# A change to a kernel

A Trainium2 kernel in Tile. Each change is traced through the code before it is run; then its result is given, and at the end why.

## The inputs

From the reference program:

~~~python
D_MODEL = 2048
BATCH = 1
SEQ = 256
DEPTH = 2
N_MIXERS = 2
N_HEADS = 8
HEAD_DIM_QK = 128
HEAD_DIM_V = 256
Q_BLOCK = 128
D_RNN = D_MODEL
N_RNN_BLOCKS = 8
RNN_BLOCK = D_RNN // N_RNN_BLOCKS
CONV_WIDTH = 4
RG_C = 8.0
D_FF = 4 * D_MODEL
D_PLE = 256
N_ATTN = (DEPTH + 1) // 2
N_REC = DEPTH // 2
EPS = 1e-6
kernel_name = 'hybrid_diffattn_rglru_sqrelu_ple'
_drawn_inputs = setup_inputs
def setup_inputs(seed: int = 0) -> dict:
    key = jax.random.key(seed)
    ks = jax.random.split(key, 32)
    f32 = jnp.float32
    D, H, DK, DV = D_MODEL, N_HEADS, HEAD_DIM_QK, HEAD_DIM_V
    def nrm(k, shape, scale):
        return jax.random.normal(k, shape, f32) * scale
    def gain(k, shape):
        return 1.0 + 0.05 * jax.random.normal(k, shape, f32)
    a_c = jax.random.uniform(ks[20], (N_REC, D_RNN), f32, 0.9, 0.999)
    s = a_c ** (1.0 / RG_C)
    lam_rec = jnp.log(s) - jnp.log1p(-s)
    return {
        'x': jax.random.normal(ks[0], (BATCH, SEQ, D), f32),
        'p': jax.random.normal(ks[1], (DEPTH, BATCH, SEQ, D_PLE), f32),
        'g_mix': gain(ks[2], (DEPTH, D)),
        'g_mlp': gain(ks[3], (DEPTH, D)),
        'g_ple': gain(ks[4], (DEPTH, D)),
        'w_qkv': nrm(ks[5], (N_ATTN, D, 4 * H * DK + H * DV), D ** -0.5),
        'g_q': gain(ks[6], (N_ATTN, DK)),
        'g_k': gain(ks[7], (N_ATTN, DK)),
        'lam_q1': nrm(ks[8], (N_ATTN, DK), 0.1),
        'lam_k1': nrm(ks[9], (N_ATTN, DK), 0.1),
        'lam_q2': nrm(ks[10], (N_ATTN, DK), 0.1),
        'lam_k2': nrm(ks[11], (N_ATTN, DK), 0.1),
        'g_sub': gain(ks[12], (N_ATTN, DV)),
        'w_o_attn': nrm(ks[13], (N_ATTN, H * DV, D), (H * DV) ** -0.5),
        'w_in_rec': nrm(ks[14], (N_REC, D, 2 * D_RNN), D ** -0.5),
        'conv_w': nrm(ks[15], (N_REC, CONV_WIDTH, D_RNN), CONV_WIDTH ** -0.5),
        'conv_b': nrm(ks[16], (N_REC, D_RNN), 0.01),
        'w_gate_a': nrm(ks[17], (N_REC, N_RNN_BLOCKS, RNN_BLOCK, RNN_BLOCK), RNN_BLOCK ** -0.5),
        'b_gate_a': nrm(ks[18], (N_REC, D_RNN), 0.01),
        'w_gate_x': nrm(ks[19], (N_REC, N_RNN_BLOCKS, RNN_BLOCK, RNN_BLOCK), RNN_BLOCK ** -0.5),
        'b_gate_x': nrm(ks[21], (N_REC, D_RNN), 0.01),
        'lam_rec': lam_rec,
        'w_o_rec': nrm(ks[22], (N_REC, D_RNN, D), D_RNN ** -0.5),
        'w_up': nrm(ks[23], (DEPTH, D, D_FF), D ** -0.5),
        'w_down': nrm(ks[24], (DEPTH, D_FF, D), D_FF ** -0.5),
        'w_ple_proj': nrm(ks[25], (DEPTH, D_PLE, D), D_PLE ** -0.5),
        'w_ple_gate': nrm(ks[26], (DEPTH, D, D), D ** -0.5),
    }
def setup_inputs(seed=0):
    import zlib
    import numpy as np
    out = dict(_drawn_inputs(seed))
    spreads = {}
    factors = {'g_ple': 7.817, 'conv_b': 4.552, 'b_gate_a': 64.0, 'b_gate_x': 30.094}
    for name, (base, spread) in spreads.items():
        noise = np.random.default_rng([zlib.crc32(name.encode()), seed]).standard_normal(out[name].shape)
        drawn = base * np.exp(spread * noise) if base else spread * noise
        out[name] = __import__('jax').numpy.asarray(drawn.astype(out[name].dtype))
    for name, factor in factors.items():
        out[name] = (out[name] * factor).astype(out[name].dtype)
    return out
~~~

## The kernel

This version passes the check below. Parts that the changes do not touch are left out, as marked.

~~~python
import math
from contextlib import ExitStack
import concourse.bass as bass
import concourse.tile as tile
from concourse import mybir
from concourse.masks import make_identity
from concourse._compat import with_exitstack
F32 = mybir.dt.float32
F32R = mybir.dt.float32r
AF = mybir.ActivationFunctionType
ALU = mybir.AluOpType
AX = mybir.AxisListType
ENG = mybir.EngineType
PSUM = bass.MemoryType.PSUM
P = 128
D = 2048
SEQ = 256
NT = SEQ // P
NH = 8
DK = 128
DV = 256
DFF = 4 * D
DPLE = 256
NB = 512
EPS = 1e-6
KT_D = D // P
KC = 4
SK = 2
W_RAW = 3
W_SPLIT = 4
GW_AT = 2
GELU_C = math.sqrt(2.0 / math.pi)
NEG = -3.0e38
# ... lines 34 to 40 stand in the diff
class Sub:
    own, blocks, form = None, None, None
    def __init__(self, chunk, k0):
        self.chunk, self.k0, self.hi, self.lo = chunk, k0, None, None
class Group:
    def __init__(self, w, k0, nk, n0, lhs, evict, flip=False):
        self.lhs, self.evict, self.nk, self.flip, self.subs, self.pre = lhs, evict, nk, flip, [], {}
        for c in range(0, nk, KC):
            n = min(KC, nk - c)
            r0 = (k0 + c) * P
            src = w[r0 : r0 + n * P, n0 : n0 + NB].rearrange("(c p) n -> p c n", p=P)
            ch = Chunk(src, n)
# ... lines 53 to 62 stand in the diff
        self.seven, self.hi, self.lo = seven, hi, lo
    def lhs(self, kt, t):
        return self.form(kt // 2, ((X11, X12), (X21, X22))[t][kt % 2])
    def form(self, j, f):
# ... lines 67 to 90 stand in the diff
                    s.blocks, s.form = bl, i
                    self.subs.append(s)
                    self.what.append((b, i, None))
            else:
                for n in range(2):
                    for j in range(BT // SK):
                        self.subs.append(Sub(bl.chunks[n], j * SK))
                        self.what.append((b, None, (n, j)))
        self.first, self.last = {}, {}
        for i, (_, form, nj) in enumerate(self.what):
# ... lines 101 to 107 stand in the diff
    def products(self, i, s):
        b, form, nj = self.what[i]
        x, out = self.hid[b], []
        if nj is None:
            _, f, k = FORMS[form]
            for j in range(2):
                out.append((k,) + x.form(j, f) + (s.hi[:, j], s.lo[:, j]))
        else:
            n, j = nj
            for t in range(NT):
                for kk in range(SK):
                    out.append((self.plain(n)[t],) + x.lhs(2 * j + kk, t) + (s.hi[:, kk], s.lo[:, kk]))
        res = []
        for n, o in enumerate(out):
            k = o[0]
            same = [m for m, q in enumerate(out) if q[0] == k]
            res.append(o + (self.first[k] == i and n == same[0], self.last[k] == i and n == same[-1]))
        return res
@with_exitstack
def trunk_kernel(ctx: ExitStack, tc, a, out):
    nc = tc.nc
    cp = ctx.enter_context(tc.tile_pool(name="cp", bufs=1))
    wraw = ctx.enter_context(tc.tile_pool(name="wraw", bufs=W_RAW))
    wsp = ctx.enter_context(tc.tile_pool(name="wsp", bufs=W_SPLIT))
# ... lines 132 to 138 stand in the diff
        return wk.tile(shape, dtype, tag="t2", name="t2", bufs=3)
    def t1(shape, dtype=F32):
        return wk.tile(shape, dtype, tag="t1", name="t1", bufs=3)
    def big(shape, dtype=F32):
        return wk.tile(shape, dtype, tag="big", name="big", bufs=4)
    sm = ctx.enter_context(tc.tile_pool(name="sm", bufs=4))
    ps_acc = ctx.enter_context(tc.tile_pool(name="ps_acc", bufs=6, space=PSUM))
    ps_tp = ctx.enter_context(tc.tile_pool(name="ps_tp", bufs=2, space=PSUM))
    def psum(shape):
        return ps_acc.tile(shape, F32, tag="acc", name="acc")
    x = a["x"][0]
    p = a["p"]
    o_v = out[0].rearrange("(t p) d -> p t d", p=P)
    state = {"tick": 0}
    pending = []
    def defer(delay, fn):
        pending.append((state["tick"] + delay, len(pending), fn))
# ... lines 156 to 176 left out
    def load_rows(rows, names, queue=nc.gpsimd):
        at = 0
        for nm in names:
            v = vec_rows(a[nm]) if nm != "conv_w" else vec_rows(a[nm][0])
            queue.dma_start(rows[at : at + v.shape[0]], v)
            at += v.shape[0]
        return at
    def columns(rows, cols):
        n = cols.shape[1]
        tp = ps_tp.tile([P, NB], F32, name="tp")
        nc.tensor.transpose(tp[:, :n], rows[:n], ident[:n, :n])
        nc.vector.tensor_copy(cols, tp[:, :n])
    G_MIX, G_MLP, G_PLE = 0, 32, 64
# ... lines 190 to 194 left out
    warm = sm.tile([P, 8], F32, name="warm", bufs=1)
# ... lines 196 to 219 left out
        for i, nm in enumerate(("lam_q1", "lam_k1", "lam_q2", "lam_k2")):
# ... lines 221 to 240 left out
    def softplus_setup():
        def t(nm):
            return sm.tile([P, 16], F32, name=nm, bufs=1)
        neg, ab, u, s, s2, acc, ser = (t("sf" + c) for c in "nausqce")
# ... lines 245 to 251 left out
        nc.vector.tensor_scalar(acc, s2, 1.0 / 19, 1.0 / 17, op0=ALU.mult, op1=ALU.add)
        for d in (15, 13, 11, 9, 7, 5, 3, 1):
            nc.vector.tensor_tensor(acc, acc, s2, op=ALU.mult)
            nc.vector.tensor_scalar_add(acc, acc, 1.0 / d)
        nc.vector.scalar_tensor_tensor(ser, in0=acc, scalar=2.0, in1=s, op0=ALU.mult, op1=ALU.mult)
        nc.vector.scalar_tensor_tensor(ser, in0=neg, scalar=0.0, in1=ser, op0=ALU.max, op1=ALU.add)
        nc.vector.tensor_scalar_mul(sp8, ser, 8.0)
        nc.vector.tensor_scalar_mul(nsp8, ser, -8.0)
    def mm3(ps, lh, ll, rh, rl, start, stop):
        nc.tensor.matmul(ps, lhsT=lh, rhs=rh, start=start, stop=False)
        nc.tensor.matmul(ps, lhsT=lh, rhs=rl, start=False, stop=False)
        nc.tensor.matmul(ps, lhsT=ll, rhs=rh, start=False, stop=stop)
    def split(hi, lo, src):
        nc.scalar.copy(hi, src)
        nc.vector.tensor_tensor(lo, src, hi.bitcast(F32), op=ALU.subtract)
    def split_scaled(hi, lo, src, scale):
        nc.scalar.activation(hi, src, AF.Copy, scale=scale)
        nc.vector.scalar_tensor_tensor(lo, in0=src, scalar=scale, in1=hi.bitcast(F32), op0=ALU.mult, op1=ALU.subtract)
    def rstd(ss, n, width, name):
        m = sm.tile([P, n], F32, name=name + "_m")
        nc.gpsimd.tensor_scalar(m, ss, 1.0 / width, EPS, op0=ALU.mult, op1=ALU.add)
# ... lines 273 to 275 left out
    def x32(shape):
        return xp.tile(shape, F32R, tag="x32", name="x32")
    class Operand:
        def __init__(self, hi, lo):
            self.hi, self.lo = hi, lo
        def lhs(self, kt, t):
            return self.hi[:, kt, t * P : (t + 1) * P], self.lo[:, kt, t * P : (t + 1) * P]
    class Wide(Operand):
        def __init__(self):
            self.both = x32([P, KT_D, 2, SEQ])
            self.hi, self.lo = self.both[:, :, 0], self.both[:, :, 1]
    class Norm(Wide):
        def __init__(self, gcol):
            super().__init__()
            self.g = gcol
            self.ss = sm.tile([P, NT, D // NB], F32, name="n_ss", bufs=2)
            self.r = self.r2 = None
        def stat(self, nb):
# ... lines 294 to 298 left out
            if nb == D // NB - 1:
                tot = sm.tile([P, NT], F32, name="n_tot", bufs=2)
                nc.vector.tensor_reduce(tot, self.ss, axis=AX.X, op=ALU.add)
                self.r = rstd(tot, NT, D, "n")
                self.r2 = sm.tile([P, NT], F32, name="n_r2", bufs=2)
                nc.gpsimd.tensor_tensor(self.r2, self.r, self.r, op=ALU.mult)
        def transpose(self, nb, b):
            tp = ps_tp.tile([P, 2, SEQ], F32, name="tp")
            k0 = nb * 4 + b * 2
            for i in range(2):
                for t in range(NT):
                    nc.tensor.transpose(
                        tp[:, i, t * P : (t + 1) * P], h[:, t, (k0 + i) * P : (k0 + i + 1) * P], ident
                    )
            for i in range(2):
                split_scaled(self.hi[:, k0 + i], self.lo[:, k0 + i], tp[:, i], gain(self.g + k0 + i))
        def rt(self, t):
            return self.r[:, t : t + 1]
        def feed(self, nb):
            self.stat(nb)
            for b in range(2):
                defer(1 + b, lambda b=b: self.transpose(nb, b))
    def stream(groups):
        subs = [s for g in groups for s in g.subs]
        chunks = []
        for s in subs:
            if not any(c is s.chunk for c in chunks[-2:]):
                chunks.append(s.chunk)
        cidx = {id(c): i for i, c in enumerate(chunks)}
        done = {"load": 0, "split": 0}
        turn = {"raw": 0, "split": 0}
        def load_to(i):
            while done["load"] < min(i + 1, len(chunks)):
                c = chunks[done["load"]]
                turn["raw"] += c.ring
                if c.ring and turn["raw"] % (W_RAW + 1) == 0:
                    c.raw = big([P, KC, NB])
                else:
                    c.raw = wraw.tile([P, KC, NB], F32, name="w_raw")
                if c.pre is not None:
                    c.pre()
                for dst, src in c.pieces:
                    if callable(src):
# ... lines 342 to 347 stand in the diff
            src = bl.of(FORMS[s.form][0])
# ... lines 349 to 358 stand in the diff
                s = subs[done["split"]]
                load_to(cidx[id(s.chunk)])
                if s.own is not None:
# ... lines 362 to 373 stand in the diff
                    if s.blocks is None:
                        split(s.hi, s.lo, s.chunk.raw[:, s.k0 : s.k0 + SK])
                    else:
                        split_form(s)
                done["split"] += 1
        j = 0
        for g in groups:
            seven = isinstance(g, SevenGroup)
            if seven:
                acc = {}
            else:
                acc = [psum([P, NB]) for _ in range(4 if g.flip else NT)]
            kt = 0
            for i, s in enumerate(g.subs):
                load_to(cidx[id(s.chunk)] + W_RAW - 1)
                if i in g.pre:
                    g.pre[i](split_to)
                split_to(j + W_SPLIT - 1)
                j += 1
                if s.own is not None:
                    continue
                if seven:
# ... lines 396 to 409 stand in the diff
                        fs = slice(f * P, (f + 1) * P)
                        for kk in range(SK):
                            k = kt + kk
                            parts = [
                                (acc[f][:, :SEQ], s.lo[:, kk, fs], x.hi[:, k]),
                                (acc[f], s.hi[:, kk, fs], x.both[:, k].rearrange("p a t -> p (a t)")),
                            ]
                            if k == 0:
                                parts.reverse()
                            for n, (o, lh, rh) in enumerate(parts):
                                nc.tensor.matmul(
                                    o, lhsT=lh, rhs=rh, start=k == 0 and n == 0, stop=k == g.nk - 1 and n == 1
                                )
                else:
                    for t in range(NT):
                        for kk in range(SK):
                            k = kt + kk
                            lh, ll = g.lhs(k, t)
                            mm3(acc[t], lh, ll, s.hi[:, kk], s.lo[:, kk], k == 0, k == g.nk - 1)
                kt += SK
                state["tick"] += 1
                run_due()
            g.evict(acc)
        run_due(everything=True)
    groups = []
    pT = {}
# ... lines 436 to 442 stand in the diff
                for t in range(NT):
                    nc.tensor.transpose(tp[:, k, t * P : (t + 1) * P], p_sb[:, t, k * P : (k + 1) * P], ident)
            split(pT[l].hi, pT[l].lo, tp)
        defer(4, transpose)
    n0 = Norm(G_MIX)
    attnT = [[big([P, 4, 3, P], F32R) for _ in range(2)] for _ in range(2)]
    qk = {}
    def qk_evict(which, hp):
        def evict(acc):
            qn = t4([P, NT, NB])
            for t in range(NT):
                nc.scalar.activation(qn[:, t], acc[t], AF.Copy, scale=n0.rt(t))
            ss = sm.tile([P, NT * 4], F32, name="q_ss")
            for t in range(NT):
                sq = t2([P, 4, DK])
                nc.scalar.activation(sq, acc[t], AF.Square, scale=n0.rt(t))
                nc.vector.tensor_reduce(ss[:, t * 4 : t * 4 + 4], sq, axis=AX.X, op=ALU.add)
            r = rstd(ss, NT * 4, DK, "q")
            def normalize():
                q8 = qn.rearrange("p t (g d) -> p (t g) d", d=DK)
                nc.vector.tensor_tensor(q8, q8, r.unsqueeze(2).broadcast_to([P, NT * 4, DK]), op=ALU.mult)
            defer(1, normalize)
            w = 0 if which == "q" else 2
            def transpose(b):
                if "t" not in qk:
                    qk["t"] = x32([P, 2, 4, 4, SEQ])
                hl = qk["t"][:, hp % 2, :, 2 * b : 2 * b + 2]
                tp = ps_tp.tile([P, 2, SEQ], F32, name="tp")
                for i in range(2):
                    g = 2 * b + i
                    for t in range(NT):
                        nc.tensor.transpose(tp[:, i, t * P : (t + 1) * P], qn[:, t, g * DK : (g + 1) * DK], ident)
                split_scaled(hl[:, w], hl[:, w + 1], tp, gqs if which == "q" else gks)
            for b in range(2):
                defer(3 + b, lambda b=b: transpose(b))
            if which == "k":
                defer(5, lambda: scores(hp))
        return evict
    def softmax(ps, heads, t, nk):
        n = len(heads)
        s = t2([P, n, 2, nk])
        for i, hd in enumerate(heads):
            nc.vector.scalar_tensor_tensor(
# ... lines 486 to 488 left out
                in1=ps[:, i],
                op0=ALU.mult,
                op1=ALU.add,
            )
        s2 = s.rearrange("p n c k -> p (n c) k")
        nm = sm.tile([P, 2 * n], F32, name="nm")
        nc.vector.tensor_reduce(nm, s2, axis=AX.X, op=ALU.max)
        nc.vector.tensor_scalar_mul(nm, nm, -1.0)
        z = sm.tile([P, n, 2], F32, name="z")
        zf = z.rearrange("p n c -> p (n c)")
        for i in range(2 * n):
            nc.scalar.activation(s2[:, i], s2[:, i], AF.Exp, bias=nm[:, i : i + 1], accum_out=zf[:, i : i + 1])
        nc.vector.reciprocal(zf, zf)
        nc.vector.tensor_scalar_mul(z[:, :, 1], z[:, :, 1], neg_lam)
        at = t1([P, n, nk])
# ... lines 504 to 509 left out
    def scores(hp):
# ... lines 511 to 517 left out
        def late(i):
            ps = psum([P, 1, 2, SEQ])
# ... lines 520 to 522 left out
        def early():
            ps = psum([P, 2, 2, P])
# ... lines 525 to 528 left out
        def transpose(i):
            tp = ps_tp.tile([P, 4, P], F32, name="tp")
            nc.tensor.transpose(tp[:, 0], at0[0][:, i], ident)
            nc.tensor.transpose(tp[:, 1], at1[i][:, 0, :P], ident)
            nc.tensor.transpose(tp[:, 2], at1[i][:, 0, P:], ident)
            hd = heads[i]
            split(attnT[hd // 4][0][:, hd % 4], attnT[hd // 4][1][:, hd % 4], tp[:, :3])
# ... lines 536 to 540 left out
    def v_evict(hp):
        def evict(acc):
# ... lines 543 to 547 left out
            def pv(t):
                ps = psum([P, 2, DV])
                for i in range(2):
                    hd = 2 * hp + i
                    blocks = [(0, 0)] if t == 0 else [(1, 0), (2, 1)]
                    for n, (b, kt) in enumerate(blocks):
                        vs = slice(i * DV, (i + 1) * DV)
                        ah, al = (at[:, hd % 4, b] for at in attnT[hd // 4])
                        mm3(ps[:, i], ah, al, vh[:, kt, vs], vl[:, kt, vs], n == 0, n == len(blocks) - 1)
                ss = sm.tile([P, 2], F32, name="o_ss")
                for i in range(2):
                    junk = t2([P, NB])
                    nc.scalar.activation(junk[:, :DV], ps[:, i], AF.Square, accum_out=ss[:, i : i + 1])
                r = rstd(ss, 2, DV, "o")
                def scale():
                    for i in range(2):
                        nc.vector.tensor_scalar_mul(on[:, t, i], ps[:, i], r[:, i : i + 1])
                defer(1, scale)
            def transpose(i):
                tp = ps_tp.tile([P, 2, SEQ], F32, name="tp")
                for hf in range(2):
                    for t in range(NT):
                        nc.tensor.transpose(
                            tp[:, hf, t * P : (t + 1) * P], on[:, t, i, hf * P : (hf + 1) * P], ident
                        )
                for hf in range(2):
                    kt = hp * 4 + 2 * i + hf
                    split_scaled(oT().hi[:, kt], oT().lo[:, kt], tp[:, hf], gss[:, hf : hf + 1])
            for t in range(NT):
                defer(1 + t, lambda t=t: pv(t))
            for i in range(2):
                defer(4 + i, lambda i=i: transpose(i))
        return evict
    def add_to_h(acc, nb, scale):
        for t in range(NT):
            hb = h[:, t, nb * NB : (nb + 1) * NB]
            if scale is None:
                nc.vector.tensor_tensor(hb, hb, acc[t], op=ALU.add)
            else:
                nc.vector.scalar_tensor_tensor(
                    hb, in0=acc[t], scalar=scale()[:, t : t + 1], in1=hb, op0=ALU.mult, op1=ALU.add
                )
    def residual_evict(nb, norm, scale=None):
        def evict(acc):
            add_to_h(acc, nb, scale)
            if norm is not None:
                norm().feed(nb)
        return evict
    def later(make):
        box = []
        def get():
            if not box:
                box.append(make())
            return box[0]
        return get
    w_qkv = a["w_qkv"][0]
    for hp in range(4):
        groups.append(Group(w_qkv, 0, KT_D, hp * NB, n0.lhs, qk_evict("q", hp)))
        groups.append(Group(w_qkv, 0, KT_D, D + hp * NB, n0.lhs, qk_evict("k", hp)))
    for hp in range(4):
        groups.append(Group(w_qkv, 0, KT_D, 2 * D + hp * NB, n0.lhs, v_evict(hp)))
    oT = later(Wide)
    n_mlp0 = later(lambda: Norm(G_MLP))
    for nb in range(4):
# ... lines 612 to 628 stand in the diff
                hid[b] = bt = batch(b)
                for j in range(2):
                    f = t4([P, 8, P]) if bt.seven else t2([P, 4, P])
                    x = f[:, X11:] if bt.seven else f
                    halves = (x[:, 0 : X21 - X11 + 1 : X21 - X11], x[:, X12 - X11 : X22 - X11 + 1])
                    for i in range(2):
                        ps = acc[2 * j + i]
                        other = t1([P, SEQ])
                        nc.scalar.copy(other, ps[:, SEQ:])
                        two = lambda v: v.rearrange("p (t c) -> p t c", t=2)
                        nc.vector.tensor_tensor(halves[i], two(ps[:, :SEQ]), two(other), op=ALU.add)
                    nc.scalar.activation(x, x, AF.Relu)
                    nc.scalar.activation(x, x, AF.Square)
                    if bt.seven:
                        nc.vector.tensor_tensor(
                            f[:, S3 : S1 + 1], f[:, X11 : X22 + 1 : X22 - X11],
                            f[:, X21 : X21 + 1].broadcast_to([P, 2, P]), op=ALU.subtract,
                        )
                        nc.vector.tensor_tensor(f[:, S2], f[:, S1], f[:, X11], op=ALU.add)
                        nc.vector.tensor_tensor(f[:, S4], f[:, X12], f[:, S2], op=ALU.subtract)
                    split(bt.hi[:, j], bt.lo[:, j], f[:, :X21] if bt.seven else f)
            return evict
        def up(b):
            g = Group(a["w_up"][l], 0, KT_D, b * NB, norm_in, up_evict(b), flip=True)
            for s in g.subs:
                s.chunk.ring = 1
            groups.append(g)
# ... lines 656 to 684 stand in the diff
            down(int(b % 4 == 0), range(max(b - 2, 0), b + 2))
        down(1, range(NBT - 2, NBT))
    def ple(l, norm_in, norm_out):
        pps, sgs = {}, {}
        def pp_evict(nb):
            def evict(acc):
                pps[nb] = v4([P, NT, NB])
                for t in range(NT):
                    nc.scalar.copy(pps[nb][:, t], acc[t])
            return evict
        def gate(acc, nb, t):
            nc.scalar.activation(sgs[nb][:, t], acc[t], AF.Sigmoid, scale=norm_in().rt(t))
        def gate_evict(nb):
            def evict(acc):
                sgs[nb] = t4([P, NT, NB])
                for t in range(NT):
                    gate(acc, nb, t)
                if nb in pps:
                    add(pps[nb], nb)
                if nb == 3 and l == 0:
                    defer(8, lambda: p_setup(1))
            return evict
        def add(pp, nb):
            for t in range(NT):
                hb = h[:, t, nb * NB : (nb + 1) * NB]
                sg = sgs[nb][:, t]
                nc.vector.tensor_tensor(sg, sg, pp[t] if isinstance(pp, list) else pp[:, t], op=ALU.mult)
                nc.vector.tensor_tensor(hb, hb, sg, op=ALU.add)
                if norm_out is None:
                    nc.sync.dma_start(o_v[:, t, nb * NB : (nb + 1) * NB], hb)
            if norm_out is not None:
                norm_out().feed(nb)
        for nb in range(4):
            g = Group(a["w_ple_gate"][l], 0, KT_D, nb * NB, lambda kt, t: norm_in().lhs(kt, t), gate_evict(nb))
            last = norm_out is None and nb == 3
            pp = Group(
                a["w_ple_proj"][l], 0, 2, nb * NB, lambda kt, t: pT[l].lhs(kt, t),
                (lambda acc: add(acc, 3)) if last else pp_evict(nb),
            )
            groups.extend([g, pp] if last else [pp, g])
# ... lines 725 to 731 left out
    def rg_tiles():
        if not rg:
            rg["h"] = [big([P, 8, SEQ]) for _ in range(2)]
            rg["r"], rg["th"] = big([P, 8, SEQ]), big([P, 8, SEQ])
        return rg
    def gate_weights():
        w = yT().both[:, 8:16]
        return w[:, :, 0], w[:, :, 1]
    def xr_evict(nb):
        half = nb // 2
        def evict(acc):
            rg_tiles()
            xr = t4([P, NT, NB])
            for t in range(NT):
                nc.scalar.activation(xr[:, t], acc[t], AF.Copy, scale=n_mix1().rt(t))
            xt = t4([P, 4, SEQ + 3])
            nc.gpsimd.memset(xt[:, :, 0:3], 0.0)
            xc = t4([P, 4, SEQ])
            xch = v4([P, 4, SEQ], F32R)
            xcl = v4([P, 4, SEQ], F32R)
            def conv(b):
                cs = slice(2 * b, 2 * b + 2)
                tp = ps_tp.tile([P, 2, SEQ], F32, name="tp")
                for i in range(2):
                    for t in range(NT):
                        c0 = (2 * b + i) * P
                        nc.tensor.transpose(tp[:, i, t * P : (t + 1) * P], xr[:, t, c0 : c0 + P], ident)
                nc.scalar.copy(xt[:, cs, 3:], tp)
                for i in range(2):
                    c = 2 * b + i
                    ct = nb * 4 + c
                    nc.scalar.activation(
                        xc[:, c], tp[:, i], AF.Identity, scale=conv_w[:, 48 + ct : 49 + ct], bias=conv_b[:, ct : ct + 1]
                    )
                    for j in range(3):
                        nc.vector.scalar_tensor_tensor(
                            xc[:, c], in0=xt[:, c, j : j + SEQ], scalar=conv_w[:, j * 16 + ct : j * 16 + ct + 1],
                            in1=xc[:, c], op0=ALU.mult, op1=ALU.add,
                        )
                split(xch[:, cs], xcl[:, cs], xc[:, cs])
            def gates(c):
# ... lines 773 to 776 left out
                ps = psum([P, 2, SEQ])
# ... lines 778 to 827 left out
    def gelu_evict(nb):
        def evict(acc):
# ... lines 830 to 840 left out
            def transpose(b):
                tp = ps_tp.tile([P, 2, SEQ], F32, name="tp")
                for i in range(2):
                    for t in range(NT):
                        c0 = (2 * b + i) * P
                        nc.tensor.transpose(tp[:, i, t * P : (t + 1) * P], y[:, t, c0 : c0 + P], ident)
                ks = slice(nb * 4 + 2 * b, nb * 4 + 2 * b + 2)
                hk = rg["h"][nb // 2][:, (nb % 2) * 4 + 2 * b : (nb % 2) * 4 + 2 * b + 2]
                hy = t2([P, 2, SEQ])
                nc.vector.scalar_tensor_tensor(hy, in0=tp, scalar=0.5, in1=hk, op0=ALU.mult, op1=ALU.mult)
                split(yT().hi[:, ks], yT().lo[:, ks], hy)
            for b in range(2):
                defer((4 if nb % 2 else 6) + b, lambda b=b: transpose(b))
        return evict
    def gate_chunk(nb):
        ch = Chunk(None, KC)
        v = lambda raw: raw.rearrange("p k n -> p (k n)").rearrange("p (n g k j) -> p n g k j", n=2, g=2, k=2)
        ch.pieces = [
            (
                lambda raw, n=n, g=g: v(raw)[:, n, g],
                a[nm][0, 2 * nb + n].rearrange("(k q) j -> q k j", q=P),
            )
            for g, nm in enumerate(("w_gate_a", "w_gate_x"))
            for n in range(2)
        ]
        subs = [Sub(ch, k) for k in range(0, KC, SK)]
        def own(s):
            es = slice(2 * s.k0, 2 * s.k0 + 4)
            gh, gl = gate_weights()
            split(gh[:, es], gl[:, es], s.chunk.raw[:, s.k0 : s.k0 + SK].rearrange("p k (e j) -> p (k e) j", e=2))
        for s in subs:
            s.own = own
        return subs
# ... lines 874 to 876 left out
    for nb, at in enumerate((1, 2, 4, 6)):
        g = rec[at]
        s0, s1 = gate_chunk(nb)
        g.subs = g.subs[:GW_AT] + [s0] + g.subs[GW_AT : GW_AT + 2] + [s1] + g.subs[GW_AT + 2 :]
    groups.extend(rec)
    n_mlp1 = later(lambda: Norm(G_MLP + 16))
    for nb in range(4):
        groups.append(Group(a["w_o_rec"][0], 0, KT_D, nb * NB, lambda kt, t: yT().lhs(kt, t), residual_evict(nb, n_mlp1)))
# ... lines 885 to 887 left out
    first = groups[0]
    chunks = [first.subs[i].chunk for i in range(0, len(first.subs), KC // SK)]
    w0 = w_qkv[: KC * P, :NB].rearrange("(c p) n -> p c n", p=P)
    chunks[0].pieces = []
    for k in range(0, KC, SK):
        chunks[0].pieces += [
            (None, lambda k=k: load_x(k * P, SK * P)),
            (lambda raw, k=k: raw[:, k : k + SK], w0[:, k : k + SK]),
        ]
    for i in range(1, 4):
        chunks[i].pre = lambda i=i: load_x(i * NB, NB)
    def feed_x(i):
        n0.transpose(i // 2, i % 2)
        if i % 2 == 1:
            n0.stat(i // 2)
    first.pre = {i: (lambda _, i=i: feed_x(i + 1)) for i in range(7)}
    def begin(split_to):
        with tc.manual_schedule(engines={ENG.DVE, ENG.Activation, ENG.PE}):
            nc.scalar.activation(warm, mhalf, AF.Copy)
            columns(rows_g, cols_g)
            for i in range(2):
                feed_x(i)
                split_to(i)
    first.pre[0] = begin
    defer(1, const_loads)
    defer(3, mask_setup)
    defer(5, const_columns)
    defer(9, lam_setup)
    defer(12, softplus_setup)
    defer(40, lambda: p_setup(0))
    stream(groups)
_INS = [
    "x", "p", "g_mix", "g_mlp", "g_ple", "w_qkv", "g_q", "g_k", "lam_q1", "lam_k1", "lam_q2", "lam_k2", "g_sub",
    "w_o_attn", "w_in_rec", "conv_w", "conv_b", "w_gate_a", "b_gate_a", "w_gate_x", "b_gate_x", "lam_rec", "w_o_rec",
    "w_up", "w_down", "w_ple_proj", "w_ple_gate",
]
_OUTS = [((1, SEQ, D), "float32")]
def kernel(**inputs):
    import numpy as _np
    import concourse.bacc as _bacc
    import concourse.tile as _tile
    from concourse import mybir as _mybir
    from concourse.bass_utils import run_bass_kernel_spmd as _run
    nc = _bacc.Bacc("TRN2", target_bir_lowering=False, num_devices=1)
    arrays, args = {}, {}
    for name in _INS:
        v = _np.ascontiguousarray(inputs[name])
        arrays[f"in_{name}_dram"] = v
        args[name] = nc.dram_tensor(f"in_{name}_dram", v.shape, _mybir.dt.from_np(v.dtype), kind="ExternalInput").ap()
    shape, dtype = _OUTS[0]
    out = nc.dram_tensor("out_0_dram", shape, _mybir.dt.from_np(_np.dtype(dtype)), kind="ExternalOutput").ap()
# ... lines 939 to 942 left out
~~~

## The check

Each version is built for the chip and then run in the instruction-level simulator with its race detector on. The run must end, and the outputs must be finite and agree with the reference within bounds. A version can fail by a data race, a semaphore race, a deadlock, NaN or inf, wrong values, a read of memory that it has not written, or a refusal by the build. The simulator fills memory that was never written with NaN and refuses most reads of bytes that still belong to an earlier tile. Tile gives a tile its slot at its first write; tiles of one tag take their slots in the order in which the code first writes them, while other ready work may be reordered; a deadlock over slots is found when the kernel is built.

## Change 1, to the kernel above

~~~diff
--- before.py
+++ after.py
@@ -34,7 +34,7 @@
 def lambda_init(i):
     return 0.8 - 0.6 * math.exp(-0.3 * i)
 class Chunk:
-    ring = 0
+    ring, more = 0, None
     def __init__(self, src, nk):
         self.nk, self.raw, self.pre = nk, None, None
         self.pieces = [(lambda raw: raw[:, :nk], src)]
@@ -53,10 +53,10 @@
             self.subs += [Sub(ch, s) for s in range(0, n, SK)]
 S3, S1, S2, S4, X11, X12, X22, X21 = range(8)
 FORMS = (
-    ("W11", X11, "P1"), ("U1", S1, "P5"), ("T2", S2, "P6"), ("T3", S3, "P7"), ("W21", X12, "P2"),
-    ("T4", X22, "P4"), ("W22", S4, "P3"),
+    ("W11", X11, "P1"), ("W21", X12, "P2"), ("W22", S4, "P3"), ("U1", S1, "P5"), ("T2", S2, "P6"),
+    ("T3", S3, "P7"), ("T4", X22, "P4"),
 )
-SUMS = {"U1": ("W11", "W12"), "T2": ("U1", "W22"), "T4": ("T2", "W21"), "T3": ("W12", "W22")}
+SUMS = {"T2": ("U1", "W22", ALU.add), "T3": ("T2", "W11", ALU.subtract), "T4": ("T2", "W21", ALU.add)}
 BT = 4
 class Batch:
     def __init__(self, seven, hi, lo):
@@ -67,24 +67,31 @@
         f -= 0 if self.seven else X11
         return self.hi[:, j, f], self.lo[:, j, f]
 class Blocks:
-    def __init__(self, w, b, n0):
+    def __init__(self, w, b, n0, seven):
         r0 = b * BT * P
         rows = w[r0 : r0 + BT * P].rearrange("(c p) n -> p c n", p=P)
-        self.chunks = [Chunk(rows[:, :, n0 + i * NB : n0 + (i + 1) * NB], BT) for i in range(2)]
-        for c in self.chunks:
+        cols = [rows[:, :, n0 + i * NB : n0 + (i + 1) * NB] for i in range(2)]
+        self.chunks = [Chunk(c, BT) for c in cols]
+        for i, c in enumerate(self.chunks):
             c.ring = 1
+            if seven:
+                half = lambda raw, i: raw[:, i * SK : (i + 1) * SK]
+                c.pieces = [(lambda raw, i=i: half(raw, i), cols[c is self.chunks[1]][:, i::2]) for i in range(2)]
+        if seven:
+            self.chunks[1].more = (lambda raw: raw[:, :SK], cols[0][:, 0::2])
         self.sums = {}
     def of(self, name):
         if name in self.sums:
             return self.sums[name]
-        return self.chunks[int(name[2]) - 1].raw[:, int(name[1]) - 1 :: 2]
+        n, k = {"W11": (0, 0), "W21": (0, 1), "U1": (1, 0), "W22": (1, 1)}[name]
+        return self.chunks[n].raw[:, k * SK : (k + 1) * SK]
 class SevenGroup:
     flip = False
-    def __init__(self, w, batches, n0, hid, middle, evict):
-        self.hid, self.middle, self.evict, self.subs, self.pre = hid, middle, evict, [], {}
+    def __init__(self, w, batches, n0, hid, done, evict):
+        self.hid, self.done, self.evict, self.subs, self.pre = hid, done, evict, [], {}
         self.what = []
         for b, seven in batches:
-            bl = Blocks(w, b, n0)
+            bl = Blocks(w, b, n0, seven)
             if seven:
                 for i, (form, _, _) in enumerate(FORMS):
                     s = Sub(bl.chunks[0 if form in ("W11", "W21") else 1], 0)
@@ -101,7 +108,6 @@
             for k in [FORMS[form][2]] if nj is None else self.plain(nj[0]):
                 self.first.setdefault(k, i)
                 self.last[k] = i
-        self.mid = max(self.last[k] for k in ("P1", "P5", "P6", "P7"))
     @staticmethod
     def plain(n):
         return (("P2", "P4"), ("P3", "Z"))[n]
@@ -132,7 +138,7 @@
     xp = ctx.enter_context(tc.tile_pool(name="xp", bufs=2))
     wk = ctx.enter_context(tc.tile_pool(name="wk", bufs=2))
     def t4(shape, dtype=F32):
-        return wk.tile(shape, dtype, tag="t4", name="t4", bufs=3)
+        return wk.tile(shape, dtype, tag="t4", name="t4", bufs=4)
     def v4(shape, dtype=F32):
         return wk.tile(shape, dtype, tag="v4", name="v4", bufs=2)
     def t2(shape, dtype=F32):
@@ -342,6 +348,8 @@
                         src()
                     else:
                         nc.sync.dma_start(dst(c.raw), src)
+                if c.more is not None:
+                    nc.gpsimd.dma_start(c.more[0](c.raw), c.more[1], accum_op=ALU.add)
                 done["load"] += 1
         def split_form(s):
             bl = s.blocks
@@ -349,10 +357,9 @@
             nc.scalar.copy(s.hi, src)
             after = FORMS[s.form + 1][0] if s.form + 1 < len(FORMS) else None
             if after in SUMS:
-                load_to(cidx[id(bl.chunks[1])])
-                one, two = (bl.of(nm) for nm in SUMS[after])
+                one, two, op = SUMS[after]
                 bl.sums[after] = t4([P, SK, NB])
-                nc.vector.tensor_tensor(bl.sums[after], one, two, op=ALU.add)
+                nc.vector.tensor_tensor(bl.sums[after], bl.of(one), bl.of(two), op=op)
             nc.vector.tensor_tensor(s.lo, src, s.hi.bitcast(F32), op=ALU.subtract)
         def split_to(i):
             while done["split"] < min(i + 1, len(subs)):
@@ -362,12 +369,8 @@
                     s.own(s)
                 else:
                     turn["split"] += s.chunk.ring
-                    at = turn["split"] % (W_SPLIT + 2) if s.chunk.ring else 2
-                    if at == 0:
+                    if s.chunk.ring and turn["split"] % (W_SPLIT + 1) == 0:
                         s.hi, s.lo = (v4([P, SK, NB], F32R) for _ in range(2))
-                    elif at == 1:
-                        both = big([P, 2, SK, NB], F32R)
-                        s.hi, s.lo = both[:, 0], both[:, 1]
                     else:
                         s.hi = wsp.tile([P, SK, NB], F32R, name="w_hi")
                         s.lo = wsp.tile([P, SK, NB], F32R, name="w_lo")
@@ -396,14 +399,15 @@
                     prods = g.products(i, s)
                     for q in prods:
                         if q[0] not in acc:
-                            acc[q[0]] = ps_tp.tile([P, NB], F32, name="tp") if q[0] in ("P3", "Z") else psum([P, NB])
+                            acc[q[0]] = ps_tp.tile([P, NB], F32, name="tp") if q[0] in ("P7", "P4") else psum([P, NB])
                     for k, lh, ll, rh, rl, first, last in prods:
                         nc.tensor.matmul(acc[k], lhsT=lh, rhs=rh, start=first, stop=False)
                         nc.tensor.matmul(acc[k], lhsT=ll, rhs=rh, start=False, stop=False)
                     for k, lh, ll, rh, rl, first, last in prods:
                         nc.tensor.matmul(acc[k], lhsT=lh, rhs=rl, start=False, stop=last)
-                    if i == g.mid:
-                        g.middle(acc)
+                    for k in acc:
+                        if g.last[k] == i:
+                            g.done(k, acc)
                 elif g.flip:
                     x = g.lhs()
                     for f in range(4):
@@ -436,7 +440,8 @@
     def p_setup(l):
         p_sb = t2([P, NT, DPLE])
         nc.gpsimd.dma_start(p_sb, p[l, 0].rearrange("(t q) d -> q t d", q=P))
-        pT[l] = Operand(*(wk.tile([P, 2, SEQ], F32R, name="pT" + c, bufs=1) for c in "hl"))
+        both = big([P, 2, 2, SEQ], F32R)
+        pT[l] = Operand(both[:, 0], both[:, 1])
         def transpose():
             tp = ps_tp.tile([P, 2, SEQ], F32, name="tp")
             for k in range(2):
@@ -612,17 +617,21 @@
         groups.append(Group(a["w_o_attn"][0], 0, KT_D, nb * NB, lambda kt, t: oT().lhs(kt, t), residual_evict(nb, n_mlp0)))
     NBT = DFF // (BT * P)
     SLOTS = 4
+    ALONE = {"P2": (0, 0), "P4": (1, 0), "P3": (0, 1), "Z": (1, 1)}
     def is_seven(b):
-        return b % 2 == 0
+        return b % SLOTS != 1
     def mlp(l, norm_in, norm_out):
         hid, space = {}, {}
         def batch(b):
+            at = b % SLOTS
             if not is_seven(b):
                 both = big([P, 2, 2, 4, P], F32R)
                 return Batch(False, both[:, 0], both[:, 1])
+            if at == 3:
+                return Batch(True, big([P, 2, 7, P], F32R), big([P, 2, 7, P], F32R))
             if "x" not in space:
                 space["x"] = x32([P, 2, 2, 2, 7, P])
-            both = space["x"][:, b % SLOTS // 2]
+            both = space["x"][:, at // 2]
             return Batch(True, both[:, 0], both[:, 1])
         def up_evict(b):
             def evict(acc):
@@ -656,29 +665,41 @@
         def down(half, bs):
             n0 = half * 2 * NB
             hs = [slice(n0 + i * NB, n0 + (i + 1) * NB) for i in range(2)]
-            keep = {}
-            def middle(acc):
-                c1, cb = t4([P, 2, NB]), t4([P, 2, NB])
-                keep["P1"], keep["M"], keep["B"], keep["N"] = c1[:, 0], c1[:, 1], cb[:, 0], cb[:, 1]
-                nc.scalar.copy(keep["P1"], acc["P1"])
-                nc.vector.tensor_tensor(keep["M"], keep["P1"], acc["P6"], op=ALU.subtract)
-                nc.vector.tensor_tensor(keep["B"], acc["P7"], keep["M"], op=ALU.add)
-                for k, o in (("M", "M"), ("N", "B")):
-                    nc.vector.scalar_tensor_tensor(
-                        keep[k], in0=acc["P5"], scalar=-1.0, in1=keep[o], op0=ALU.mult, op1=ALU.subtract
-                    )
+            keep, have = {}, set()
+            def add(t, n, part):
+                hb = h[:, t, hs[n]]
+                nc.vector.scalar_tensor_tensor(
+                    hb, in0=part, scalar=norm_in().r2[:, t : t + 1], in1=hb, op0=ALU.mult, op1=ALU.add
+                )
+            def done(k, acc):
+                have.add(k)
+                if k in ALONE:
+                    add(*ALONE[k], acc[k])
+                if k == "P1":
+                    c1 = t4([P, 2, NB])
+                    keep["P1"], keep["M"] = c1[:, 0], c1[:, 1]
+                    nc.scalar.copy(keep["P1"], acc["P1"])
+                if "A" not in have and {"P1", "P6"} <= have:
+                    have.add("A")
+                    nc.vector.tensor_tensor(keep["M"], keep["P1"], acc["P6"], op=ALU.subtract)
+                if "B" not in have and {"A", "P7"} <= have:
+                    have.add("B")
+                    cb = t4([P, 2, NB])
+                    keep["B"], keep["N"] = cb[:, 0], cb[:, 1]
+                    nc.vector.tensor_tensor(keep["B"], acc["P7"], keep["M"], op=ALU.add)
+                if "M" not in have and {"B", "P5"} <= have:
+                    have.add("M")
+                    for q, o in (("M", "M"), ("N", "B")):
+                        nc.vector.scalar_tensor_tensor(
+                            keep[q], in0=acc["P5"], scalar=-1.0, in1=keep[o], op0=ALU.mult, op1=ALU.subtract
+                        )
             def evict(acc):
-                r2 = norm_in().r2
-                for t, n, ps, other in ((0, 0, "P2", "P1"), (1, 0, "P4", "B"), (0, 1, "P3", "M"), (1, 1, "Z", "N")):
-                    hb = h[:, t, hs[n]]
-                    for part in (acc[ps], keep[other]):
-                        nc.vector.scalar_tensor_tensor(
-                            hb, in0=part, scalar=r2[:, t : t + 1], in1=hb, op0=ALU.mult, op1=ALU.add
-                        )
+                for q, at in (("P1", (0, 0)), ("B", (1, 0)), ("M", (0, 1)), ("N", (1, 1))):
+                    add(*at, keep[q])
                 if bs[-1] == NBT - 1:
                     for n in range(2):
                         norm_out().feed(2 * half + n)
-            groups.append(SevenGroup(a["w_down"][l], [(b, is_seven(b)) for b in bs], n0, hid, middle, evict))
+            groups.append(SevenGroup(a["w_down"][l], [(b, is_seven(b)) for b in bs], n0, hid, done, evict))
         for b in range(0, NBT, 2):
             up(b)
             up(b + 1)
~~~

### Trace

1. Hunks in order.
- `Chunk` gains `more`.
- `FORMS` is reordered; `SUMS` carries an ALU op (T3 = T2 − W11).
- `Blocks` takes `seven`, loads row halves contiguously, and gives chunk 1 an accumulating piece.
- `SevenGroup` swaps `middle` for `done`; `mid` goes.
- Tag `t4`: bufs 3 to 4.
- `load_to` issues a gpsimd DMA with `accum_op=ALU.add` into `raw[:, :SK]`.
- `split_form` sums with the listed op and drops its `load_to`.
- `split_to` drops the `big` alternative for hi/lo; period 6 becomes 5.
- PSUM: `ps_tp` now serves P7 and P4, `ps_acc` the others.
- `p_setup`: pT moves from tags `pTh`/`pTl` (bufs=1) to one tile of tag `big`.
- `is_seven` is now `b % SLOTS != 1`; batches at 3 take two `big` tiles.
- `down` is rewritten with `done`, `add`, `ALONE`.

2. Space. `t4` grows by one slot; its largest printed tile is `xt`, 4·259·4 = 4144 B. The two pT tiles freed 2·2048 = 4096 B. Net growth is tens of bytes; the total cannot be formed. `big` stays at 8192 B (`[P, 8, SEQ]`); `[P, 2, 7, P]` is 7168 B. Nothing grows there.

3. Algebra. Is U1 right? Chunk 1's first half receives `cols[1][:, 0::2]` (W12); `more` adds `cols[0][:, 0::2]` (W11): U1 = W11 + W12. T2 = U1 + W22, and T3 = T2 − W11 = W12 + W22, the former definition. T4 = T2 + W21, as before. `of` maps W11, W21 to chunk 0 halves 0, 1 and U1, W22 to chunk 1 halves 0, 1, matching the pieces. The values agree.

4. Is the accumulating DMA legal and ordered? The Trainium skill gives accumulation to the GpSimd path only, and the issue is `nc.gpsimd.dma_start`. It also warns that another write to the same bytes must be awaited through its semaphore; the sync load writes the same tile, so the tracked write-after-write dependency supplies that wait. Dtypes are both F32, without a cast.

5. Removed `load_to(cidx[id(bl.chunks[1])])`. Who loads chunk 1 before T2 is formed? T2 is formed while splitting U1, whose Sub uses chunk 1 through `0 if form in ("W11", "W21") else 1`; `split_to` calls `load_to` for it. W22, split just before U1, is also chunk 1. For T3 and T4, W11 and W21 in chunk 0 were loaded earlier and Tile holds their slot until the last reader. Closed.

6. `done` combining. A needs P1 and P6, B needs A and P7, M needs B and P5. `last` for P1 comes at W11 in the last seven batch, P5, P6, P7 at U1, T2, T3. In sequence P1, P5, P6, P7: the copy, then A, B, and M with N. Each DVE instruction has at most one PSUM input. For M, `q="M"` rewrites M as −P5 − M, then N as −P5 − B; B survives for `evict`. Each of P2, P4, P3, Z is added alone; the four kept parts follow. P1–P3, P5, P6, Z make six `ps_acc` tiles and P7, P4 two `ps_tp`, exactly bufs 6 and 2.

7. Tag `big`, four slots (`bufs=4` untouched). When does pT[0] take one? `defer(40, lambda: p_setup(0))`, then `defer(4, transpose)`: first write about tick 44. It is read by `pT[l].lhs` in `ple(0)`, so the slot is held through attention and MLP 0.

8. Attention. `attnT` is four `big` tiles. Each group gives 8 ticks; `k` of hp 2 evicts at tick 48, so `scores(2)`, the first writer of `attnT[1]`, runs at tick 53 or later, after pT[0]. `attnT[0]` is released only by `pv` of hp 0 and 1, whose V groups follow all q/k groups. Live: `attnT[0]` two, pT[0], `attnT[1][0]`; `attnT[1][1]` is a fifth. Its `split` keeps a `ps_tp` tile occupied; heads 4 and 5 would fill both. Transposes for hp 3's k then stall, `scores(3)` cannot write its `acc` tiles, and hp 1's V accumulators follow those in the `acc` tag; `pv(1)` would never free `attnT[0]`. The delays of the head transposes (lines 536 to 540) are left out, so this cycle rests partly on them.

9. MLP 0, with printed lines. Downs run over 0..1, then 0..3, 2..5, 4..7. At `down(0, range(0, 4))`, batch 1 holds one `big` (`at == 1`), batch 3 two (`at == 3`), pT[0] one: four of four. Does a raw chunk want `big` there? `turn["raw"] % (W_RAW + 1) == 0` means every fourth ring chunk. An up group has 4, a down 2 per batch, so counts stay multiples of 4 at group starts: chunks 3 and 7 of this down take `big`. Chunk 3 is batch 1's second column half.

10. Which comes first in the tag? `load_to(... + W_RAW - 1)` looks two chunks ahead, so up(3)'s last sub loads only chunks 0 and 1 of the down, while batch 3's tiles are written in up(3)'s evict. Chunk 3's load therefore comes fifth. Who can release? Batch 1 needs this down's matmuls on chunk 3 itself. Batch 3 needs later chunks of this accumulation and the next down. Every holder waits for the chunk and the chunk waits for a holder. Reordering ready work breaks none of these data dependencies.

11. Weighing. DMA accumulation, sums and PSUM counts close on the printed lines. The move of pT into `big`, with three `big` tiles of hidden batches beside it, leaves no slot for the ring chunk; that cycle is independent of schedule, and attention probably meets one earlier. A slot deadlock is found at build, ahead of any value. The forecast is a deadlock.

Verdict before the run: it deadlocks (chance of passing: 8 in 100).

### Result

The version deadlocked.

~~~text
DeadlockException: Deadlock detected!
Tile big_106 (needed by I-1729, InstTensorTensor from kernel.py::272) is waiting for a slot of tag 'big' (without tag= or offset=, a tile's tag is its name) of pool 'wk' (bufs=4); all of that tag's slots are held by big_103, big_104, big_105, big_1265.
Tile tp_1771 (needed by I-1772, InstMatmult from kernel.py::479) is waiting for a slot of tag 'tp' (without tag= or offset=, a tile's tag is its name) of pool 'ps_tp' (bufs=2); all of that tag's slots are held by tp_1724, tp_1747.
Tile w_hi_2156 (needed by I-2158, InstTensorCopy from kernel.py::271) is waiting for a slot of tag 'w_hi' (without tag= or offset=, a tile's tag is its name) of pool 'wsp' (bufs=4); all of that tag's slots are held by w_hi_2017, w_hi_2055, w_hi_2091, w_hi_2118.
Tile w_raw_2291 (needed by I-2292, InstDMACopy from kernel.py::350) is waiting for a slot of tag 'w_raw' (without tag= or offset=, a tile's tag is its name) of pool 'wraw' (bufs=3); all of that tag's slots are held by w_raw_2116, w_raw_2202, w_raw_2248.
If the tiles on a line above must be live at the same time, raise bufs= for their tag or give some of them another tag.
  line 960, in kernel: with _tile.TileContext(nc) as tc:
~~~

## Trying a fix

Step 8 found it: big_103, big_104 and big_105 are attnT tiles, big_1265 is pT[0], and big_106 is attnT[1][1]. Steps 9 and 10 show its MLP twin; pT[1] would likewise stand beside four rg_tiles. Each pT must start late, just before its ple.

~~~diff
--- before.py
+++ after.py
@@ -700,4 +700,6 @@
                     for n in range(2):
                         norm_out().feed(2 * half + n)
+                    if half == 0:
+                        p_setup(l)
             groups.append(SevenGroup(a["w_down"][l], [(b, is_seven(b)) for b in bs], n0, hid, done, evict))
         for b in range(0, NBT, 2):
@@ -723,6 +725,4 @@
                 if nb in pps:
                     add(pps[nb], nb)
-                if nb == 3 and l == 0:
-                    defer(8, lambda: p_setup(1))
             return evict
         def add(pp, nb):
@@ -936,5 +936,4 @@
     defer(9, lam_setup)
     defer(12, softplus_setup)
-    defer(40, lambda: p_setup(0))
     stream(groups)
 _INS = [
~~~

Each pT now starts during the last down, over batches 14 and 15. There big holds two tiles of batch 15, one ring chunk and pT: four of four. The transpose comes after four ticks, before P7 takes its tp tile at the sixth sub, and ple follows. Attention and rg_tiles get all four slots. SBUF use is unchanged. The main risk is a fault in the rewritten down that the deadlock hid. Chance of passing: 80 in 100.

The patched version passed the check.

The run confirms that the patched version builds and passes, with all four `big` slots left to attention; it was not run on a chip. The patch cures the fault for the check and keeps pT in `big`. It gives up the early start of both `p_setup` calls, whose load and transposes now fall in the last `down`. No run tested the move of `p_setup(1)` alone, so its need is not proven. Nor must pT start late in every cure: tags of its own would also keep it out of `big`, if the space allows them.

## Why change 1 failed

Tile's rule decides the case: a slot stays held until its tile's last reader is done, so a tag needs a slot for each of its tiles that must be live at the same time. Before the change, pT had its own tags, `"pT" + c` with `bufs=1`, so `defer(40, lambda: p_setup(0))` could run early and hold pT until `ple(0)` without taking a slot from `attnT` or the hidden batches.

On a chip. The build stops while the instructions are being ordered, so no program exists and nothing reaches a chip.

The trace in hindsight. Steps 7 and 8 hold and decided it: pT[0] at tick 44, `attnT[1]` after 53, and a fifth tile for four slots. Step 8 leaned on head-transpose delays that are left out; the message settles that doubt. "Transposes for hp 3's k" remains open: the message names neither q nor k, and q's come earlier, at 59 and 60 against 67 and 68.

The MLP cycle of steps 9 and 10 was never reached by a run. Recounted, it holds: 1 + 2 + 1 slots plus a ring chunk makes five. The patched version lacks it: without pT the sum is four.

To carry over. When a long-lived tile moves from its own tag into a shared one, list every tile of that tag live between its first write and last read, and compare the count with `bufs`. A count above `bufs` deadlocks only where no holder can reach its last use before the waiting tile is written; otherwise the tile just waits. Compare the deferral tick of its first write with those of its neighbours.
